# A change to a kernel

A Trainium2 kernel in Tile. Each change is traced through the code before it is run; then its result is given, and at the end why.

## The inputs

From the reference program:

~~~python
D_MODEL = 1024
BATCH = 1
SEQ = 512
DEPTH = 2
HEAD_DIM = 64
A_Q_HEADS = 8
A_KV_HEADS = 2
A_GROUP = A_Q_HEADS // A_KV_HEADS
WINDOW = 128
BLOCK = 128
B_HEADS = 8
A_WIDTH = A_Q_HEADS * HEAD_DIM
A_KV_WIDTH = A_KV_HEADS * HEAD_DIM
B_WIDTH = B_HEADS * HEAD_DIM
ATTN_WIDTH = A_WIDTH + B_WIDTH
ATTN_SPLITS = (A_WIDTH, A_KV_WIDTH, A_KV_WIDTH, B_WIDTH, B_WIDTH, B_WIDTH, B_HEADS, ATTN_WIDTH)
ATTN_IN = sum(ATTN_SPLITS)
REL_BUCKETS = 32
REL_MAX_EXACT = 16
REL_MAX_DIST = 128
LRU_WIDTH = D_MODEL
LRU_BLOCKS = 8
LRU_BLOCK_W = LRU_WIDTH // LRU_BLOCKS
CONV_WIDTH = 4
LRU_C = 8.0
N_ATTN_LAYERS = (DEPTH + 1) // 2
N_LRU_LAYERS = DEPTH // 2
EPS = 1e-6
NSA_HEADS = 8
NSA_GROUPS = 2
NSA_HPG = NSA_HEADS // NSA_GROUPS
CMP_LEN = 32
CMP_STRIDE = 16
CMP_HIDDEN = 256
SEL_BLK = 64
N_SEL = 16
WINDOW_2 = 512
DSA_HEADS = 8
DSA_KV_RANK = 128
IDX_HEADS = 8
IDX_DIM = 64
DSA_TOPK = 256
DIFF_HEADS = 8
DIFF_DIM = 64
D_FF = 4 * D_MODEL
NUM_BUCKETS = 32
MAX_DISTANCE = 128
def setup_inputs(seed=0):
    out = dict(first_inputs(seed))
    for name, value in second_inputs(seed + 1).items():
        if name != "x":
            out[name + "_2"] = value
    return out
def setup_inputs(seed=0):
    import zlib
    import numpy as np
    out = dict(_drawn_inputs(seed))
    spreads = {}
    factors = {'rel_bias': 8.0,
     'norm_g': 6.516,
     'ada_b': 2.855,
     'attn_sinks': 8.0,
     'attn_b_f': 3.394,
     'lru_conv_b': 4.838,
     'lru_b_a': 8.0,
     'lru_b_x': 8.0,
     'ada_b_2': 3.618,
     'nsa_pe_k_2': 8.0,
     'nsa_w1_k_2': 3.467,
     'nsa_w2_k_2': 3.543,
     'dsa_kv_norm_2': 8.0,
     'diff_subln_2': 8.0}
    for name, (base, spread) in spreads.items():
        noise = np.random.default_rng([zlib.crc32(name.encode()), seed]).standard_normal(out[name].shape)
        drawn = base * np.exp(spread * noise) if base else spread * noise
        out[name] = __import__('jax').numpy.asarray(drawn.astype(out[name].dtype))
    for name, factor in factors.items():
        out[name] = (out[name] * factor).astype(out[name].dtype)
    return out
~~~

## The kernel

This version passes the check below. Parts that the changes do not touch are left out, as marked.

~~~python
import math
from contextlib import ExitStack
import numpy as np
import concourse.bass as bass
import concourse.tile as tile
from concourse import mybir
from concourse._compat import with_exitstack
F32 = mybir.dt.float32
F32R = mybir.dt.float32r
AF = mybir.ActivationFunctionType
OP = mybir.AluOpType
AX = mybir.AxisListType
PSUM = bass.MemoryType.PSUM
DRAM = bass.MemoryType.DRAM
D = 1024
S = 512
KC = D // 128
NB = S // 128
BIG = 1e30
# ... lines 20 to 26 stand in the diff
RAW_W = 1040
def _t(a, n=128):
    return ((a, a + n),)
def _pair(base, j):
    return _t(base + j * 64, 64) + _t(base + (j + 4) * 64, 64)
def _weave(w, a):
    out, used = [], 0
    for i, x in enumerate(w):
        out.append(x)
        want = -(-(i + 1) * len(a) // len(w))
        out += a[used:want]
        used = want
    return out + a[used:]
def _ada_src(s):
    return (f"ada_w/{s}", 0) if s < 2 else (f"ada_w_2/{(s - 2) // 2}", 3 * D * (s % 2))
def _ada_cols(s):
    src, b = _ada_src(s)
    return [("c", src, _t(b + j * 128) + _t(b + D + j * 128), (s, j, k)) for j in range(KC) for k in range(2)]
def _ada_row(s):
    src, b = _ada_src(s)
    return [("r", src, _t(b + 2 * D + q * 256, 256), (s, q, k)) for q in range(4) for k in range(2)]
# ... lines 48 to 53 left out
def _out(src, k0, c, scale=None):
    return [("o", src, (k0 + g, half), scale) for half in range(2) for g in range(0, c, 2)]
def _mlp(l, s):
    items, k = [], 0
    for n, c in enumerate(MLP_CHUNKS):
        last = n == len(MLP_CHUNKS) - 1
        items += _cols(f"mlp_w1_2/{l}", 128 * k, c) + _out(f"mlp_w2_2/{l}", k, c, s if last else None)
        k += c
    return items
def _items():
# ... lines 64 to 67 left out
    for j in range(KC):
# ... lines 69 to 94 left out
def _width(it):
# ... lines 96 to 100 left out
    return {"w": KC, "k": 1}.get(kind, KC // 2) * sum(b - a for a, b in p)
ITEMS = _items()
# ... lines 103 to 105 left out
CSTS = [("ident", 128), ("ones", 128), ("tri", 128), ("cmask", 128), ("cm", 128)]
# ... lines 107 to 112 left out
VOFF, NV = _offsets(VECS)
ROFF, NR = _offsets(ROWS)
COFF, NCST = _offsets(CSTS)
def _bucket(n):
    n = np.maximum(n, 0)
    nf = np.maximum(n, 1).astype(np.float32)
    large = 16 + (np.log(nf / np.float32(16)) / np.float32(math.log(8.0)) * np.float32(16)).astype(np.int32)
    return np.where(n < 16, n, np.minimum(large, 31))
def _constants():
    p = np.arange(128)[:, None]
    c = np.zeros((128, NCST), np.float32)
    def put(n, a):
        o, w = COFF[n]
        c[:, o:o + w] = a.reshape(128, w)
    put("ident", np.eye(128))
    put("ones", np.ones((128, 128)))
    put("tri", (p <= np.arange(128)[None, :]))
    n = np.arange(32)[None, None, :]
# ... lines 131 to 145 stand in the diff
        name, l = src.split("/")
        return i[name][int(l)]
    swap = np.concatenate([np.r_[j * 64:j * 64 + 64, (j + 4) * 64:(j + 4) * 64 + 64] for j in range(4)] + [np.arange(512, 1024)])
    parts = []
    for kind, src, p, extra in ITEMS:
        if src == "uk_uv":
            a = np.concatenate([i["dsa_w_uk_2"][0].reshape(128, 512), i["dsa_w_uv_2"][0].reshape(128, 512)], axis=1)
        elif kind == "o":
            m = mat(src)
            if src.startswith(("attn", "ev")):
                m = m[swap]
            k, half = p
            a = m[k * 128:k * 128 + 256, half * 512:half * 512 + 512].reshape(2, 128, 512).transpose(1, 0, 2)
        elif kind == "n":
            a = mat(src)[p[0] * 128:(p[0] + p[1]) * 128].reshape(p[1], 128, extra).transpose(1, 0, 2)
        else:
            m = np.concatenate([mat(src)[:, a:b] for a, b in p], axis=1)
            a = m.reshape(KC, 128, m.shape[1]).transpose(1, 0, 2)
            if kind == "k":
                a = a[:, extra:extra + 1]
            elif kind != "w":
                k = extra if kind == "t" else extra[2]
                a = a[:, 4 * k:4 * k + 4]
        parts.append(a.reshape(128, -1))
    w = np.concatenate(parts, axis=1)
# ... lines 171 to 173 left out
    for s in range(6):
        b = i["ada_b"][s] if s < 2 else i["ada_b_2"][(s - 2) // 2][3 * D * (s % 2):]
        ab += [col(b[:D]), col(b[D:2 * D])]
        gate.append(b[2 * D:3 * D])
    def pe(a):
        return a[0].reshape(16, 2, 64).transpose(1, 2, 0).reshape(128, 16)
    vec = {"c": col(i["c"][0]), "c2": col(i["c_2"][0]), "ng": col(i["norm_g"].reshape(-1)), "adab": np.concatenate(ab, 1),
# ... lines 181 to 186 left out
    row = {"fg": i["final_g"], "lng": i["ln_g_2"], "lnb": i["ln_b_2"], "gate": np.concatenate(gate), "sink": i["attn_sinks"][0],
           "bf": i["attn_b_f"][0], "kvn": i["dsa_kv_norm_2"][0], "lam": i["diff_lam_2"][0]}
    cst, oh = _constants()
    return {
        "x": i["x"][0].reshape(NB, 128, D).transpose(1, 0, 2).reshape(128, NB * D),
        "wts": w,
        "vec": np.concatenate([vec[n] for n, _ in VECS], axis=1),
        "row": np.concatenate([row[n].reshape(-1) for n, _ in ROWS])[None, :],
        "tab": np.concatenate([i["rel_bias"], i["rel_bias_2"]], axis=1),
        "lruw": np.stack([i["lru_w_a"][0], i["lru_w_x"][0]]).transpose(2, 0, 1, 3).reshape(128, 2048),
        "cst": cst,
        "oh": oh,
    }
@with_exitstack
def tile_two_blocks(ctx: ExitStack, tc: tile.TileContext, A: dict, out: bass.AP, dbg=None):
    nc = tc.nc
    V, ACT, G, PE = nc.vector, nc.scalar, nc.gpsimd, nc.tensor
# ... lines 204 to 206 left out
    dr = ctx.enter_context(tc.tile_pool(name="dr", bufs=1, space=DRAM))
    count = [0]
    def tl(shape, tag, bufs=1, dt=F32):
        count[0] += 1
        return sb.tile(shape, dt, tag=tag, bufs=bufs, name=f"{tag}_{count[0]}")
    NPS = {"A": 4, "B": 2, "C": 2}
    def pt_(tag):
        count[0] += 1
        return pp.tile([128, 512], F32, tag=tag, bufs=NPS[tag], name=f"ps{tag}_{count[0]}")
    def buf(k, dt=F32):
        return tl([128, KC, S], f"P{k}", 1, dt)
    def new_h(k):
        return buf(k, F32R), buf(k + 1, F32R)
    def show(name, ap):
        if dbg is not None and name in dbg:
# ... lines 222 to 232 stand in the diff
    def cc(name):
        o, w = COFF[name]
        return cst[:, o:o + w]
    def row_ap(name, a, n, parts=128):
        o, w = ROFF[name]
        r = A["row"]
        return bass.AP(tensor=r.tensor, offset=r.offset + o + a, ap=[[0, parts], [1, n]])
    ident, ones, tri, cmask, cm = (cc(n) for n in ("ident", "ones", "tri", "cmask", "cm"))
    srow = tl([128, 8 + 8 + 128], "srow")
    sink, bfrow, kvn = srow[:, 0:8], srow[:, 8:16], srow[:, 16:144]
    half_neg = tl([128, 1], "expo")
    V.memset(half_neg, -0.5)
    mneg = tl([128, 1], "mneg")
    V.memset(mneg, -1.0 / D)
    def small(n, tag="sm", bufs=8):
        return tl([128, n], f"{tag}{n}", bufs)
    def rsqrt(o, v):
        n = v.shape[-1]
        G.tensor_tensor(o, v, half_neg.to_broadcast([128, n]) if n > 1 else half_neg, OP.pow)
    cact = tl([128, 16], "cact")
    cth = small(16)
    ACT.activation(cth, vc("c", 0, 16), AF.Tanh, scale=0.5)
    V.scalar_tensor_tensor(cact, cth, 1.0, vc("c", 0, 16), OP.add, OP.mult)
    V.tensor_scalar(cact, cact, 0.5, None, OP.mult)
    NRAW, NHI, LOOK = 3, 4, 2
    woff = [0]
    for it in ITEMS:
        woff.append(woff[-1] + _width(it))
    is_w = [it[0] in "wtok" for it in ITEMS]
    word, n = [], 0
# ... lines 263 to 269 stand in the diff
    NFIRST = 3 * KC
    first_raw = [tl([128, 4, 1024], f"P{k}") for k in (2, 3)]
    def room(i):
        n = 8 if i < NFIRST else NRAW
        return i - n < (0 if i < NFIRST else NFIRST) or done[i - n]
    def load():
        while st["loaded"] < len(ITEMS) and room(st["loaded"]):
            i = st["loaded"]
# ... lines 278 to 283 stand in the diff
        kind, src, p, s = ITEMS[i]
        if kind == "o" and s is not None:
            flush()
            f = slice(p[1] * 512, p[1] * 512 + 512)
            v = raw[i][:, :w].rearrange("p (k n) -> p k n", k=2)
            G.tensor_tensor(v, v, grow[s][:, None, f].to_broadcast([128, 2, 512]), OP.mult)
        h, l = tl([128, RAW_W], "whi", NHI, F32R), tl([128, RAW_W], "wlo", NHI, F32R)
        ACT.copy(h[:, :w], raw[i][:, :w])
        (G if kind == "k" else V).tensor_tensor(l[:, :w], raw[i][:, :w], h.bitcast(F32)[:, :w], OP.subtract)
        hl[i] = h, l
    def flush():
        while pend:
            pend.pop(0)()
    def ada(i):
        kind, src, p, (s, j, kh) = ITEMS[i]
        c0 = (0 if s < 2 else 8) + 4 * kh
        r = raw[i][:, :4 * 256].rearrange("p (k n) -> p k n", k=4)
        if kh == 0:
            while len(pend) >= 2:
                pend.pop(0)()
            st["acc"] = tl([128, 256], "adacc", 3)
        acc = st["acc"]
        for k in range(4):
# ... lines 307 to 336 stand in the diff
            w = _width(ITEMS[i])
            if is_w[i]:
                k = {"w": KC, "t": 4, "o": 2, "k": 6}[ITEMS[i][0]]
                self.h, self.l = (t[:, :w].rearrange("p (k n) -> p k n", k=k) for t in hl[i])
            else:
                self.h = raw[i][:, :w].rearrange("p (k n) -> p k n", k=ITEMS[i][2][1])
    def can(i):
        return not is_w[i] or word[i] < NHI or word[i] - NHI in released
    def process():
        i = st["proc"]
        load()
        assert st["loaded"] > i and can(i), (i, ITEMS[i])
        if ITEMS[i][0] in "cr":
            ada(i)
            done[i] = True
        else:
            if is_w[i]:
                split(i)
                done[i] = True
            ready.append(i)
# ... lines 357 to 363 stand in the diff
            process()
        w = Weight(ready.pop(0))
        ahead()
        return w
    def rel(w):
        if is_w[w.i]:
            released.add(word[w.i])
        else:
            done[w.i] = True
            load()
        ahead()
    def mm3(ps, lh, ll, rh, rl, start, stop):
        PE.matmul(ps, lh, rh, start=start, stop=False)
        PE.matmul(ps, lh, rl, start=False, stop=False)
        PE.matmul(ps, ll, rh, start=False, stop=stop)
    def fm_k(ps, w, h, k, t0=0, n=S):
        mm3(ps[:, t0:t0 + n], w.h[:, k, :], w.l[:, k, :], h[0][:, k, t0:t0 + n], h[1][:, k, t0:t0 + n], k == 0, k == KC - 1)
    def tm_half(ps, w, n, h, tb, kh):
        t = slice(tb * 128, tb * 128 + 128)
        for k in range(4):
            mm3(ps[:, :n], h[0][:, 4 * kh + k, t], h[1][:, 4 * kh + k, t], w.h[:, k, :n], w.l[:, k, :n],
                k + kh == 0, k + kh == 4)
    late, defer = [], []
    def run_late():
        while late:
            late.pop(0)()
    def run_deferred(n=None):
        for _ in range(len(defer) if n is None else n):
            defer.pop(0)()
    def fm_steps(h, ev):
        box = {}
        def a():
            n = len(defer)
            box["w"], box["ps"] = get(), pt_("A")
# ... lines 398 to 400 left out
        def b():
            for k in range(4, KC):
                fm_k(box["ps"], box["w"], h, k)
            rel(box["w"])
            late.append(lambda: ev(box["ps"]))
        return [a, b]
    def tm_steps(h, n, ev):
        box = {}
        def step(tb):
            def f():
                nd = len(defer)
                if tb == 0:
                    box["w"] = [get(), get()]
                ps = pt_("A")
                for kh in range(2):
                    tm_half(ps, box["w"][kh], n, h, tb, kh)
                    if tb == NB - 1:
                        rel(box["w"][kh])
                run_deferred(nd)
                late.append(lambda: ev(tb, ps))
# ... lines 421 to 429 left out
    def copy_to(dst, scale=None):
        def ev(ps):
            if scale is None:
                ACT.copy(dst, ps)
            else:
                ACT.mul(dst, ps, scale)
        return ev
    def rms(src, dst, eps):
        ss, v, rs = small(1), small(1), small(1)
        ACT.activation(dst, src, AF.Square, accum_out=ss)
        V.tensor_scalar(v, ss, 1.0 / D, eps, OP.mult, OP.add)
        rsqrt(rs, v)
        V.tensor_scalar(dst, src, rs, None, OP.mult)
    def layer_norm(src, sums):
        nm, ss, v, rs = small(1), small(1), small(1), small(1)
        V.scalar_tensor_tensor(nm, sums[:, 0:1], sums[:, 1:2], mneg, OP.add, OP.mult)
        junk = tl([128, D], "z", 4)
        ACT.activation(junk, src, AF.Square, bias=nm, accum_out=ss)
        V.tensor_scalar(v, ss, 1.0 / D, 1e-5, OP.mult, OP.add)
        rsqrt(rs, v)
        V.tensor_scalar(src, src, nm, rs, OP.add, OP.mult)
    def to_h(half, n, sc, bc, h):
        for b in range(4):
            ps = pt_("B")
            for q in range(2):
                for t in range(2):
                    PE.transpose(ps[:, q * 256 + t * 128:q * 256 + t * 128 + 128],
                                 n[:, 2 * half + t, (2 * b + q) * 128:(2 * b + q) * 128 + 128], ident)
            for q in range(2):
                c = 2 * b + q
                f = tl([128, 512], "h32", 3)
                t = slice(half * 256, half * 256 + 256)
                ACT.activation(f[:, :256], ps[:, q * 256:q * 256 + 256], AF.Identity, bias=bc[:, c:c + 1], scale=sc[:, c:c + 1])
                if q == 0:
                    V.tensor_copy(h[0][:, c, t], f[:, :256])
                else:
                    ACT.copy(h[0][:, c, t], f[:, :256])
                V.tensor_tensor(h[1][:, c, t], f[:, :256], h[0].bitcast(F32)[:, c, t], OP.subtract)
    def split_to(h, c, f):
        ACT.copy(h[0][:, c, :], f)
        V.tensor_tensor(h[1][:, c, :], f, h[0].bitcast(F32)[:, c, :], OP.subtract)
    def mod_cols(s, g, b=None):
        o, _ = VOFF["adab"]
        ab = vec[:, o + 16 * s:o + 16 * s + 16].rearrange("p (a b) -> p a b", a=2)
        t = tl([128, 2, 8], "adat", 2)
        V.tensor_tensor(t, ada_col[s], ab, OP.add)
        sc = tl([128, 2, 8], "modc", 2)
        V.tensor_scalar(sc[:, 1, :], t[:, 1, :], 1.0, None, OP.add)
        if b is None:
# ... lines 479 to 485 left out
    def opening(s, n, h, g, b, pieces):
        box = {}
        def a():
            flush()
            box["m"] = mod_cols(s, g, b)
            to_h(0, n, *box["m"], h)
        def rest():
            ws, pss = {}, {}
            for half in range(2):
# ... lines 495 to 497 left out
                while i < len(pieces):
                    if pieces[i][0] == "tm":
                        n_, e = pieces[i][1]
                        if half == 0:
                            ws[i] = [get(), get()]
                        for tb in (2 * half, 2 * half + 1):
                            ps = pt_("A")
                            for kh in range(2):
                                tm_half(ps, ws[i][kh], n_, h, tb, kh)
                                if tb == NB - 1:
                                    rel(ws[i][kh])
# ... lines 509 to 512 left out
                    if half == 0:
                        for j in js:
                            ws[j], pss[j] = get(), pt_("A")
                    for k in range(KC):
                        for j in js:
                            fm_k(pss[j], ws[j], h, k, half * 256, 256)
                    if half:
                        for j in js:
                            rel(ws[j])
# ... lines 522 to 524 left out
    def accumulate(s, tb, f, ps, alpha):
        flush()
        t = tl([128, 512], "h32", 3)
        V.tensor_tensor(t, ps, grow[s][:, f], OP.mult)
        if alpha is None:
# ... lines 530 to 532 left out
    def out_steps(s, y, k0, alpha):
        box = {}
        def step(half, tb):
            f, t = slice(half * 512, half * 512 + 512), slice(tb * 128, tb * 128 + 128)
            def go():
                if tb == 0:
                    box[half] = [get(), get()]
                ps = pt_("A")
                for k in range(4):
                    w = box[half][k // 2]
                    mm3(ps, y[0][:, k0 + k, t], y[1][:, k0 + k, t], w.h[:, k % 2, :], w.l[:, k % 2, :], k == 0, k == 3)
                    if tb == NB - 1 and k % 2:
                        rel(w)
                late.append(lambda: accumulate(s, tb, f, ps, alpha))
            return go
        return [step(half, tb) for half in range(2) for tb in range(NB)]
    def out_chunk(s, y, c, alpha):
        for half in range(2):
            pss = [pt_("A") for _ in range(NB)]
            for g in range(0, c, 2):
                w = get()
                for tb in range(NB):
                    t = slice(tb * 128, tb * 128 + 128)
                    for k in range(2):
                        mm3(pss[tb], y[0][:, g + k, t], y[1][:, g + k, t], w.h[:, k, :], w.l[:, k, :], g + k == 0, g + k == c - 1)
                rel(w)
            for tb in range(NB):
                accumulate(s, tb, slice(half * 512, half * 512 + 512), pss[tb], alpha)
    def out_last(y, k0, fin, mid=None):
        ws = [get() for _ in range(4)]
        for tb in range(NB):
            t = slice(tb * 128, tb * 128 + 128)
            sums = small(2)
            for half in range(2):
                f = slice(half * 512, half * 512 + 512)
                ps = pt_("A")
                for k in range(4):
                    w = ws[2 * half + k // 2]
                    mm3(ps, y[0][:, k0 + k, t], y[1][:, k0 + k, t], w.h[:, k % 2, :], w.l[:, k % 2, :], k == 0, k == 3)
                    if tb == NB - 1 and k % 2:
                        rel(w)
                V.tensor_tensor_reduce(x[:, tb, f], ps, x[:, tb, f], scale=1.0, scalar=0.0, op0=OP.add, op1=OP.add,
                                       accum_out=sums[:, half:half + 1])
                if tb == NB - 1 and half == 0 and mid is not None:
                    mid()
            fin(tb, sums)
    def row(name, k):
        t = tl([128, D], "bias", 2)
        G.dma_start(t, row_ap(name, k * D, D))
        return t
    def affine(g, b):
        for tb in range(NB):
# ... lines 585 to 616 stand in the diff
        total, taken = len(fill), 0
        def pop(upto):
            nonlocal taken
            while taken < min(upto, total):
                fill[taken]()
                taken += 1
        if units:
            units[0]["P"]()
        for i in range(n + 3):
            if i < n:
                units[i]["S"]()
            if 0 <= i - 2 < n:
                units[i - 2]["N"]()
            if i < n:
# ... lines 631 to 633 left out
            pop(total * (2 * i + 1) // (2 * n + 4))
# ... lines 635 to 637 left out
            pop(total * (2 * i + 2) // (2 * n + 4))
# ... lines 639 to 641 left out
        while taken < total:
            pop(taken + 1)
            run_late()
    def qk(ps, q, k):
        PE.matmul(ps, q, k, start=True, stop=True)
    def softmax_front(segs, z, ps, m, l):
        for i, g in enumerate(segs):
            c = slice(g["o"], g["o"] + g["n"])
            V.tensor_tensor_reduce(z[:, g["b"], c], ps[g["b"]][:, c], g["bias"], scale=1.0, scalar=g.get("init", 3e38),
                                   op0=OP.add, op1=OP.min, accum_out=m[:, i:i + 1])
        for i, g in enumerate(segs):
            c = slice(g["o"], g["o"] + g["n"])
            ACT.activation(z[:, g["b"], c], z[:, g["b"], c], AF.Exp, bias=m[:, i:i + 1], scale=-1.0, accum_out=l[:, i:i + 1])
    def transposes(z, b, lo, hi_, dst, eng):
        ps = pt_("B")
        for c in range(lo, hi_, 128):
            PE.transpose(ps[:, c:c + 128], z[:, b, c:c + 128], ident)
        (ACT.copy if eng else V.tensor_copy)(dst[:, b, lo:hi_], ps[:, lo:hi_])
    def unit(segs, pv_blocks, coef=None, before=None, sums=None, finish=None):
# ... lines 661 to 665 left out
        def s_():
            u["ps"] = [pt_("A"), pt_("A")]
            for g in segs:
                qk(u["ps"][g["b"]][:, g["o"]:g["o"] + g["n"]], g["q"], g["k"])
        def m_():
            u["m"], u["l"] = small(nseg, "sg"), small(nseg, "sg")
            softmax_front(segs, u["z"], u["ps"], u["m"], u["l"])
            if sums is not None:
                sums(segs, u["m"], u["l"])
        def n_():
            r = small(nseg, "sg")
            V.reciprocal(r, u["l"])
            if coef is not None:
                coef(segs, r)
            for i, g in enumerate(segs):
# ... lines 681 to 687 left out
        def v_():
            for b, c, v, o, start, stop in pv_blocks:
                PE.matmul(o(), v, u["pt"][:, b, c:c + 128], start=start, stop=stop)
            if finish is not None:
                finish()
        u.update(P=p_, S=s_, M=m_, N=n_, T=t_, V=v_)
# ... lines 694 to 697 left out
    def dense_unit(qbs, q, k, v, before, pvo, coef=None, first=True, last=True, finish=None):
        segs, blocks = [], []
        for b in range(2):
            o = 0
            for qb in qbs:
                n = (qb + 1) * 128
                segs.append(dict(b=b, o=o, n=n, q=q[halves(b), qb * 128:qb * 128 + 128], k=k[halves(b), 0:n], qb=qb))
                o += n
        for g in segs[:len(qbs)]:
            for kb in range(g["qb"] + 1):
                for b in range(2):
                    blocks.append((b, g["o"] + kb * 128, v(b, kb), pvo(b, g["qb"]), first and kb == 0, last and kb == g["qb"]))
        return unit(segs, blocks, coef, before, None, finish)
    pvs = {}
    def pv_out(j, b, qb):
        def o():
            if j not in pvs:
                pvs[j] = pt_("C")
            return pvs[j][halves(b), qb * 128:qb * 128 + 128]
        return o
    def causal_bias(ha, hb):
        bt = {}
        def before(z, segs):
            if not bt:
                bt[0] = bias_pair(ha, hb)
            for g in segs:
                g["bias"] = bt[0][:, g["b"], 512 - g["n"]:512]
        return before
    load()
    nst = tl([128, NB, D], "acc")
# ... lines 728 to 771 stand in the diff
    ee = tl([128, 6, S], "e")
# ... lines 773 to 779 stand in the diff
    bv = ac[:, 0:2, :].rearrange("p a b -> p (a b)").rearrange("p (t c) -> p t c", t=NB)
    avT = ac[:, 2, 0:512]
    V.tensor_copy(ak, first_ps[4])
    V.tensor_copy(avT, first_ps[5])
    def av_transpose():
        ps = pt_("B")
        for tb in range(NB):
            PE.transpose(ps[:, tb * 128:tb * 128 + 128], avT[:, tb * 128:tb * 128 + 128], ident)
        V.tensor_copy(av, ps.rearrange("p (a b) -> p a b", a=NB))
    defer.append(av_transpose)
    ftok = tl([128, NB, 8], "ftok")
    def ev_f(tb, ps):
        V.tensor_tensor(ftok[:, tb, :], ps[:, 0:8], bfrow, OP.add)
        ACT.copy(bv[:, tb, 0:252], ps[:, 8:260])
    def softplus_neg(o, v, n):
        t = tl([128, 512], "h32", 3)
# ... lines 796 to 810 left out
    frow = dr.tile([8, S], F32, name="frow")
    def forget_sums():
        softplus_neg(nlogf.rearrange("p a b -> p (a b)"), ftok.rearrange("p a b -> p (a b)"), 32)
        def sums():
            ps = pt_("B")
            for tb in range(NB):
                for t2 in range(tb + 1):
                    PE.matmul(ps[:, tb * 8:tb * 8 + 8], tri if t2 == tb else ones, nlogf[:, t2, :], start=t2 == 0, stop=t2 == tb)
            V.tensor_copy(nftot, ps[:, 0:32].rearrange("p (a b) -> p a b", a=NB))
            def rows():
                ps = pt_("B")
                for tb in range(NB):
                    PE.transpose(ps[0:8, tb * 128:tb * 128 + 128], nftot[:, tb, :], ident)
                fs = tl([8, S], "h32", 3)
                V.tensor_scalar(fs, ps[0:8, :], -1.0, None, OP.mult)
                G.dma_start(frow, fs)
            defer.append(rows)
        defer.append(sums)
    def silu_to(dst):
        def ev(ps):
            th = tl([128, 512], "h32", 3)
            ACT.activation(th, ps, AF.Tanh, scale=0.5)
            V.scalar_tensor_tensor(dst, th, 1.0, ps, OP.add, OP.mult)
        return ev
    def stage(j):
        def fin():
            ACT.copy(fa[:, j, :], pvs[j])
        return fin
    units = []
    for j in range(4):
        bt = {}
        def before(z, segs, j=j, bt=bt):
            if not bt:
                bt[0] = bias_pair(j, j + 4, 256)
            for g in segs:
                g["bias"] = bt[0][:, g["b"], 256 - g["n"]:256]
                g["init"] = nsink[:, j + 4 * g["b"]:j + 4 * g["b"] + 1]
        def sums(segs, m, l, j=j):
            es = small(4, "sg")
            for b in range(2):
                ACT.activation(es[:, 2 * b:2 * b + 2], m[:, 2 * b:2 * b + 2], AF.Exp, bias=sink[:, j + 4 * b:j + 4 * b + 1], scale=1.0)
            V.tensor_tensor(l, l, es, OP.add)
        for u2 in range(2):
            segs, blocks = [], []
            for b in range(2):
                for r in range(2):
                    qb = 2 * u2 + r
                    n = 256 if qb else 128
                    segs.append(dict(b=b, o=r * 256 + 256 - n, n=n, q=aq[halves(b), j, qb * 128:qb * 128 + 128],
                                     k=ak[halves(b), qb * 128 + 128 - n:qb * 128 + 128]))
            for r in range(2):
                qb = 2 * u2 + r
                kbs = [qb - 1, qb] if qb else [qb]
                for kb in kbs:
                    for b in range(2):
                        blocks.append((b, r * 256 + (kb - qb + 1) * 128, av[:, kb, 64 * b:64 * b + 64], pv_out(j, b, qb),
                                       kb == kbs[0], kb == qb))
            units.append(unit(segs, blocks, None, before, sums, stage(j) if u2 else None))
    fill = tm_steps(h, 260, ev_f)
    fill += tm_steps(h, 260, lambda tb, ps: ACT.copy(bv[:, tb, 252:512], ps[:, :260]))
    fill.append(forget_sums)
    for j in range(4):
        fill += fm_steps(h, copy_to(bk[:, j, :]))
# ... lines 874 to 880 stand in the diff
        def before(z, segs, j=j, fbt=fbt):
            if not fbt:
                t = tl([128, 2, 512], "bias", 2)
                G.dma_start(t, bass.AP(tensor=frow[0:1, :].tensor, offset=frow[0:1, :].offset + 2 * j * S,
                                       ap=[[0, 128], [S, 2], [1, S]]))
                fbt[0] = t
            for g in segs:
                b, o, n, qb = g["b"], g["o"], g["n"], g["qb"]
                G.tensor_scalar(z[:, b, o:o + n], fbt[0][:, b, :n], 1.0, nftot[:, qb, 2 * j + b:2 * j + b + 1], OP.mult, OP.add)
                G.tensor_tensor(z[:, b, o + n - 128:o + n], z[:, b, o + n - 128:o + n], cm, OP.add)
                g["bias"] = z[:, b, o:o + n]
        for qbs in QGROUPS:
            units.append(dense_unit(qbs, bq[:, j, :], bk[:, j, :], lambda b, kb, j=j: bv[:, kb, 128 * j + 64 * b:128 * j + 64 * b + 64],
# ... lines 894 to 896 left out
    def gated(c):
        def f():
            if not y:
                y.extend(new_h(0))
            t = tl([128, 512], "h32", 3)
# ... lines 902 to 905 left out
    for c in range(KC):
# ... lines 907 to 914 left out
    n1 = tl([128, NB, D], "acc")
    h = new_h(2)
    wax = [tl([128, 8, 128], "pt", 2) for _ in range(2)]
    for k in range(2):
        G.dma_start(wax[k].rearrange("p a b -> p (a b)"), A["lruw"][:, k * 1024:k * 1024 + 1024])
# ... lines 920 to 925 left out
    def lru_front(c):
        def ev(ps):
            if not L:
                L["hs"], t = buf(0), buf(1)
                L["a"], L["w"] = t[:, 0:4, :], t[:, 4:8, :]
                a = tl([128, NB, D], "acc")
                L["gx"] = a[:, 0:2, :].rearrange("p a b -> p (a b)").rearrange("p (t c) -> p t c", t=4)
            xp = tl([128, D], "z", 4)
            V.memset(xp[:, 0:3], 0.0)
            ACT.copy(xp[:, 3:515], ps)
            xc = tl([128, 512], "h32", 3)
# ... lines 937 to 939 left out
            def rest():
                pr, pi = pt_("B"), pt_("B")
                PE.matmul(pr, wax[0][:, c, :], xc, start=True, stop=True)
                PE.matmul(pi, wax[1][:, c, :], xc, start=True, stop=True)
                rt, t = xp[:, 512:1024], xp[:, 0:512]
                a, w, gx = (L[n][:, c % 4, :] for n in ("a", "w", "gx"))
                ACT.activation(rt, pr, AF.Tanh, bias=hb[:, c:c + 1], scale=0.5)
                it = tl([128, 512], "h32", 3)
                ACT.activation(it, pi, AF.Tanh, bias=hb[:, 8 + c:9 + c], scale=0.5)
                ACT.activation(t, rt, AF.Tanh, bias=sp4[:, c:c + 1], scale=sp4[:, c:c + 1])
                ACT.activation(a, rt, AF.Exp, bias=sp4[:, c:c + 1], scale=sp4[:, c:c + 1])
# ... lines 951 to 953 left out
            defer.append(rest)
        return ev
    def lru_scan(c4):
        def f():
            for c in range(c4, c4 + 4):
                ACT.activation(L["w"][:, c % 4, :], L["w"][:, c % 4, :], AF.Sqrt, scale=-0.25)
# ... lines 960 to 969 left out
    for c in range(2, KC):
# ... lines 971 to 976 left out
    def lru_gate(c):
        def ev(ps):
            th = tl([128, 512], "h32", 3)
            ACT.activation(th, ps, AF.Tanh, scale=0.5)
# ... lines 981 to 983 left out
    for c in range(KC):
# ... lines 985 to 989 left out
        if c == KC - 1:
            y = new_h(2)
            for k in range(KC - 1):
                split_to(y, k, L["hs"][:, k, :])
        run_late()
    split_to(y, KC - 1, L["hs"][:, KC - 1, :])
# ... lines 996 to 998 left out
    ee = tl([128, 6, S], "e")
# ... lines 1000 to 1003 left out
    def ev_first(tb, ps):
# ... lines 1005 to 1007 left out
        for q in range(2):
            ACT.copy(ik2[:, 0, 64 * q:64 * q + 64], ps[:, 0:64])
        V.tensor_scalar(iwt[:, tb, :], ps[:, 64:72], 8.0 ** -0.5 * 64.0 ** -0.5, None, OP.mult)
        ACT.activation(gt[:, tb, :], ps[:, 200:224], AF.Tanh, scale=0.5)
# ... lines 1012 to 1019 left out
        def tr():
            pb = pt_("B")
            for q in range(2):
                PE.transpose(pb[:, q * 128:q * 128 + 128], ik2[:, q, :], ident)
            ACT.copy(ikT[:, tb * 128:tb * 128 + 128], pb[:, 0:128])
            ACT.copy(ckT[:, tb * 128:tb * 128 + 128], pb[:, 128:256])
        defer.append(tr)
    def iq_to(j):
        def ev(ps):
            if not B2:
                B2["fa"], B2["fb"] = buf(2), buf(3)
            ACT.copy(B2["fb"][:, j, :], ps)
# ... lines 1032 to 1035 left out
    def rms_in_place(tb):
        ss, v, rs = small(1), small(1), small(1)
        junk = tl([128, D], "z", 4)
        ACT.activation(junk, x[:, tb, :], AF.Square, accum_out=ss)
        V.tensor_scalar(v, ss, 1.0 / D, 1e-6, OP.mult, OP.add)
# ... lines 1041 to 1051 left out
    ac = tl([128, NB, D], "acc")
# ... lines 1053 to 1056 left out
    def top_round(qb, last):
        def f():
# ... lines 1059 to 1061 left out
            if last:
                V.tensor_scalar(isc[qb], isc[qb], GONE, BIG, OP.not_equal, OP.mult)
        return f
    def index_steps():
        def step(qb, jp):
            n = 128 * qb + 128
            def f():
                pss = [pt_("A"), pt_("A")]
                for b in range(2):
                    qk(pss[b][:, :n], iq[halves(b), jp, qb * 128:qb * 128 + 128], ikT[halves(b), 0:n])
                def after():
                    for b in range(2):
                        t = tl([128, 512], "h32", 3)
# ... lines 1075 to 1080 left out
                    if jp == 3:
                        V.tensor_tensor(isc[qb][:, n - 128:n], isc[qb][:, n - 128:n], cm, OP.subtract)
                        for r in range(TOPK // 8):
                            rounds.append(top_round(qb, r == TOPK // 8 - 1))
                late.append(after)
            return f
        return [step(qb, jp) for qb in (3, 2, 1) for jp in range(4)]
    def top(n):
        for _ in range(min(n, len(rounds))):
            rounds.pop(0)()
    xw = {}
    def ev_window(name):
        def ev(ps):
            z = tl([128, 2, 512], "z", 4)
            for g in range(2):
                ACT.copy(z[0:64, g, :], ps[halves(g), :])
                V.tensor_copy(z[64:128, g, 0:511], ps[halves(g), 1:512])
            xw[name] = tl([128, 16, 2, NCMP], "pt", 2)
            for g in range(2):
                for a in range(2):
                    src = z[:, g, 16 * a:16 * a + 496].rearrange("p (n r t) -> p r n t", r=8, t=2)[:, :, :, 0]
                    G.tensor_tensor(xw[name][:, 8 * a:8 * a + 8, g, :], src,
# ... lines 1103 to 1105 left out
    for k, ev in enumerate((ev_window("k"), ev_window("v"), copy_to(ksT), copy_to(kwT))):
# ... lines 1107 to 1117 left out
    def compress(name):
        pss = [pt_("A"), pt_("A")]
        for q in range(4):
            w = get()
            for mt in range(2):
                for l in range(4):
                    lp = 4 * q + l
                    PE.matmul(pss[mt][:, 0:62], w.h[:, l, mt * 128:mt * 128 + 128],
                              xw[name][:, lp, :, :].rearrange("p g n -> p (g n)"), start=lp == 0, stop=lp == 15)
            rel(w)
            top(1)
        run_deferred()
        ut = tl([128, 512], "h32", 3)
# ... lines 1131 to 1136 left out
        ACT.activation(t, t, AF.Tanh, scale=math.sqrt(2.0 / math.pi))
        if name == "k":
            V.scalar_tensor_tensor(u, t, 1.0, u, OP.add, OP.mult)
            def fin():
                ps = pt_("C")
                for g in range(2):
                    for mt in range(2):
                        PE.matmul(ps[halves(g), 0:NCMP], vc("w2k", 64 * mt, 64), u[:, mt, g * NCMP:g * NCMP + NCMP],
                                  start=mt == 0, stop=mt == 1)
                V.tensor_scalar(kcT[:, 0:NCMP], ps[:, 0:NCMP], 0.5, None, OP.mult)
        else:
            hv = tl([128, 512], "h32", 3).rearrange("p (a b c d) -> p a b c d", a=2, b=2, c=4)
# ... lines 1149 to 1153 left out
            def fin():
                ps = pt_("C")
                for g in range(2):
                    for mt in range(2):
                        PE.matmul(ps[:, 64 * g:64 * g + 64], hv[:, mt, g].rearrange("p a b -> p (a b)"), vc("w2v", 64 * mt, 64),
                                  start=mt == 0, stop=mt == 1)
                V.tensor_scalar(vcr.rearrange("p a b -> p (a b)"), ps[:, 0:128], 0.5, None, OP.mult)
        defer.append(fin)
# ... lines 1162 to 1164 left out
    G.memset(bcm, BIG)
    for hp in range(4):
        t = bias_pair(8 + hp, 12 + hp)
        for b in range(2):
            for qb in range(NB):
                m = min(8 * qb + 7, NCMP)
                G.tensor_copy(bcm[:, qb, 4 * b + hp, 0:m], t[:, b, 415 - 128 * qb:415 - 128 * qb + 16 * (m - 1) + 1:16])
    def ev_v(tb, ps):
        ACT.copy(vs[:, tb, :], ps[:, 0:128])
        ACT.copy(vw[:, tb, :], ps[:, 128:256])
        top(1)
    run(tm_steps(h, 256, ev_v))
    wu = get()
    ukv = wu.h.rearrange("p k n -> p (k n)")
    for jp in range(4):
        ps = pt_("A")
        PE.matmul(ps, ukv[:, jp * 128:jp * 128 + 128], ckT, start=True, stop=True)
        ACT.copy(kh_[:, jp, :], ps)
    for tb in range(NB):
        ps = pt_("A")
        PE.matmul(ps, ckT[:, tb * 128:tb * 128 + 128], ukv[:, 512:1024], start=True, stop=True)
        ACT.copy(vh[:, tb, :], ps)
    rel(wu)
# ... lines 1188 to 1191 left out
    def compressed(qb):
        def f():
            t = slice(qb * 128, qb * 128 + 128)
            pss = [pt_("A"), pt_("A")]
# ... lines 1196 to 1198 left out
            def after():
# ... lines 1200 to 1208 left out
                ACT.activation(zf, zf, AF.Exp, scale=-1.0)
# ... lines 1210 to 1215 left out
                def fin():
                    pb = pt_("B")
                    for b in range(2):
                        PE.transpose(pb[:, b * 128:b * 128 + 128], zt[:, 0, b * 128:b * 128 + 128], ident)
                    ACT.copy(pct[:, :, t], pb[:, 0:256].rearrange("p (a b) -> p a b", a=2))
                defer.append(fin)
            late.append(after)
# ... lines 1223 to 1229 left out
    def finish_plain(c):
        def fin():
            if not y:
                y.extend(new_h(0))
            ACT.copy(y[0][:, c, :], pvs[c])
# ... lines 1235 to 1238 left out
    for hp in range(4):
        before = causal_bias(8 + hp, 12 + hp)
# ... lines 1241 to 1247 left out
        def tail(qbs, hp=hp):
            def f():
                for qb in qbs:
                    for b in range(2):
                        PE.matmul(pvs[hp][halves(b), qb * 128:qb * 128 + 128], vcr[32 * hp:32 * hp + 32, b, :],
# ... lines 1253 to 1257 left out
        for qbs in QGROUPS:
            units.append(dense_unit(qbs, nq[:, hp, :], ksT, lambda b, kb: vs[:, kb, 64 * b:64 * b + 64], before, pvo, coef(1), qbs == QGROUPS[0], False))
            units.append(dense_unit(qbs, nq[:, hp, :], kwT, lambda b, kb: vw[:, kb, 64 * b:64 * b + 64], before, pvo, coef(2), False, False,
                                    tail(qbs)))
    tops = []
    while rounds:
        tops.append(rounds.pop(0))
    pipeline(units, tops)
    units = []
    for j in range(4):
        bt = {}
        def before(z, segs, j=j, bt=bt):
            if not bt:
                bt[0] = bias_pair(16 + 2 * j, 17 + 2 * j)
            for g in segs:
                b, o, n, qb = g["b"], g["o"], g["n"], g["qb"]
                g["bias"] = bt[0][:, b, 512 - n:512]
                if qb:
                    G.tensor_tensor(z[:, b, o:o + n], g["bias"], isc[qb], OP.add)
# ... lines 1277 to 1328 left out
        run(tm_steps(h, 256, lambda tb, ps, j=j: (ACT.copy if tb % 2 else V.tensor_copy)(ac[:, tb, 256 * j:256 * j + 256], ps[:, :256])))
# ... lines 1330 to 1415 left out
        before = causal_bias(8 + 2 * hd, 9 + 2 * hd)
# ... lines 1417 to 1434 left out
        ACT.activation(junk, xt, AF.Square, bias=nm, accum_out=ss)
# ... lines 1436 to 1458 left out
~~~

## The check

Each version is built for the chip and then run in the instruction-level simulator with its race detector on. The run must end, and the outputs must be finite and agree with the reference within bounds. A version can fail by a data race, a semaphore race, a deadlock, NaN or inf, wrong values, a read of memory that it has not written, or a refusal by the build. The simulator fills memory that was never written with NaN and refuses most reads of bytes that still belong to an earlier tile. Tile gives a tile its slot at its first write; tiles of one tag take their slots in the order in which the code first writes them, while other ready work may be reordered; a deadlock over slots is found when the kernel is built.

## Change 1, to the kernel above

~~~diff
--- before.py
+++ after.py
@@ -20,7 +20,7 @@
 GONE = -3e38
 ALPHA = 4.0 ** 0.25
 LAMBDA_INIT = 0.8 - 0.6 * math.exp(-0.3)
-BL = 640
+BAND, BL = 384, 640
 NCMP = 31
 TOPK = 128
 MLP_CHUNKS = (8, 8, 8, 4, 4)
@@ -131,15 +131,11 @@
     d = 128 * np.arange(4)[None, :, None] + p[:, :, None] - 16 * n - 31
     put("cmask", ((d >= 0) & (n < NCMP)))
     put("cm", np.where(p < np.arange(128)[None, :], BIG, 0.0))
-    oh = np.zeros((33, 2 * BL), np.float32)
-    for k, (d, ok) in enumerate(((511 - np.arange(BL), None), (255 - np.arange(BL), 128))):
-        valid = (d >= 0) if ok is None else (d >= 0) & (d < ok)
-        b = _bucket(d)
-        for i in range(BL):
-            if valid[i]:
-                oh[b[i], k * BL + i] = -1.0
-            else:
-                oh[32, k * BL + i] = BIG
+    oh = np.zeros((33, BAND + BL), np.float32)
+    for o, d, valid in ((0, 255 - np.arange(BAND), lambda d: (d >= 0) & (d < 128)), (BAND, 511 - np.arange(BL), lambda d: d >= 0)):
+        v, b, i = valid(d), _bucket(d), np.arange(len(d))
+        oh[b[v], o + i[v]] = -1.0
+        oh[32, o + i[~v]] = BIG
     return c, oh
 def _arrays(i):
     def mat(src):
@@ -222,11 +218,12 @@
             nc.sync.dma_start(dbg[name], ap)
     vec = tl([128, NV], "vec")
     nc.sync.dma_start(vec, A["vec"])
-    cst = tl([128, NCST], "cst")
-    ACT.dma_start(cst, A["cst"])
-    x = tl([128, NB, D], "x")
-    for tb in range(NB):
-        ACT.dma_start(x[:, tb, :], A["x"][:, tb * D:(tb + 1) * D])
+    x, cst, tab = tl([128, NB, D], "x"), tl([128, NCST], "cst"), tl([33, 24], "tab")
+    erow = tl([128, 6, S], "e").rearrange("p a b -> p (a b)")
+    V.memset(tab, 1.0)
+    G.dma_start(tab[0:32, :], A["tab"])
+    G.dma_start(erow[0:33, 0:BAND + BL], A["oh"])
+    G.dma_start(cst, A["cst"])
     def vc(name, a=0, n=None):
         o, w = VOFF[name]
         return vec[:, o + a:o + (w if n is None else a + n)]
@@ -263,7 +260,7 @@
     for f in is_w:
         word.append(n)
         n += f
-    st = {"loaded": 0, "proc": 0, "acc": None, "adaps": "C"}
+    st = {"loaded": 0, "proc": 0, "acc": None, "go": False}
     raw, hl = {}, {}
     ready, released, done = [], set(), [False] * len(ITEMS)
     ada_col, grow, pend = {}, {}, []
@@ -278,6 +275,8 @@
             w = _width(ITEMS[i])
             raw[i] = first_raw[i // 4 % 2][:, i % 4, :] if i < NFIRST else tl([128, RAW_W], "wraw", NRAW)
             nc.sync.dma_start(raw[i][:, :w], A["wts"][:, woff[i]:woff[i] + w])
+            for tb in {0: (0,), 1: (1, 2, 3)}.get(i, ()):
+                nc.sync.dma_start(x[:, tb, :], A["x"][:, tb * D:(tb + 1) * D])
             st["loaded"] = i + 1
     def split(i):
         w = _width(ITEMS[i])
@@ -307,30 +306,41 @@
             if k + kh == 0:
                 V.tensor_scalar(acc, r[:, k, :], cact[:, c0:c0 + 1], None, OP.mult)
             else:
-                V.scalar_tensor_tensor(acc, r[:, k, :], cact[:, c0 + k:c0 + k + 1], acc, OP.mult, OP.add)
+                (G if kh else V).scalar_tensor_tensor(acc, r[:, k, :], cact[:, c0 + k:c0 + k + 1], acc, OP.mult, OP.add)
         if kh == 0:
             return
         if kind == "c":
-            if s > 0 and j == 0:
+            if j == 0:
                 ada_col[s] = tl([128, 2, 8], "adac", 4)
             def fin():
-                ps = pt_(st["adaps"])
+                ps = pt_("C")
                 for q in range(2):
                     PE.matmul(ps[:, q:q + 1], acc[:, q * 128:q * 128 + 128], ones[:, 0:1], start=True, stop=True)
-                if s == 0:
-                    first_cols(j, ps)
-                else:
-                    V.tensor_copy(ada_col[s][:, :, j], ps[:, 0:2])
+                V.tensor_copy(ada_col[s][:, :, j], ps[:, 0:2])
         else:
             if j == 0:
                 grow[s] = tl([128, D], "grow")
                 G.dma_start(grow[s], row_ap("gate", s * D, D))
             def fin():
-                ps = pt_(st["adaps"])
+                ps = pt_("C")
                 PE.matmul(ps[:, :256], ones, acc, start=True, stop=True)
                 g = grow[s][:, j * 256:j * 256 + 256]
                 V.scalar_tensor_tensor(g, ps[:, :256], 0.0 if s < 2 else 1.0, g, OP.add, OP.add)
         pend.append(fin)
+    def first_ada(accs):
+        i = st["proc"]
+        load()
+        for k in range(4):
+            for kh in range(2):
+                r = raw[i + kh][:, k * 256:k * 256 + 256]
+                if k == 0:
+                    V.tensor_scalar(accs[kh], r, cact[:, 4 * kh:4 * kh + 1], None, OP.mult)
+                else:
+                    V.scalar_tensor_tensor(accs[kh], r, cact[:, 4 * kh + k:4 * kh + k + 1], accs[kh], OP.mult, OP.add)
+        G.tensor_tensor(accs[0], accs[0], accs[1], OP.add)
+        done[i] = done[i + 1] = True
+        st["proc"] = i + 2
+        load()
     class Weight:
         def __init__(self, i):
             self.i = i
@@ -357,7 +367,7 @@
         st["proc"] = i + 1
         load()
     def ahead():
-        while st["proc"] < len(ITEMS) and len(ready) < LOOK and st["loaded"] > st["proc"] and can(st["proc"]):
+        while st["go"] and st["proc"] < len(ITEMS) and len(ready) < LOOK and st["loaded"] > st["proc"] and can(st["proc"]):
             process()
     def get():
         while not ready:
@@ -585,32 +595,29 @@
             G.tensor_tensor(x[:, tb, :], x[:, tb, :], g, OP.mult)
             if b is not None:
                 G.tensor_tensor(x[:, tb, :], x[:, tb, :], b, OP.add)
-    tab = tl([33, 24], "tab")
-    brow = dr.tile([24, BL], F32, name="brow")
+    brow = [dr.tile([8, BAND], F32, name="brow0"), dr.tile([16, BL], F32, name="brow1")]
+    brep = [dr.tile([8, 128, BAND], F32, name="brep0"), dr.tile([16, 128, BL], F32, name="brep1")]
     def bias_rows():
-        ohb = tl([128, 6, S], "e").rearrange("p a b -> p (a b)")
-        oh, bsb = ohb[0:33, 0:2 * BL], ohb[0:16, 2 * BL:4 * BL]
-        G.dma_start(oh, A["oh"])
+        oh, bsb = erow[0:33, 0:BAND + BL], erow[0:16, BAND + BL:2 * (BAND + BL)]
+        parts = []
+        for c0, n, o, w in ((0, 8, 0, BAND), (8, 16, BAND, 512), (8, 16, BAND + 512, BL - 512)):
+            ps = pt_("A")
+            PE.matmul(ps[:n, :w], tab[:, c0:c0 + n], oh[:, o:o + w], start=True, stop=True)
+            parts.append((bsb[:n, o:o + w], ps[:n, :w]))
         def rest():
-            for k, (c0, n) in enumerate(((8, 16), (0, 8))):
-                for a in range(0, BL, 512):
-                    w = min(512, BL - a)
-                    ps = pt_("B")
-                    PE.matmul(ps[:n, :w], tab[:, c0:c0 + n], oh[:, k * BL + a:k * BL + a + w], start=True, stop=True)
-                    ACT.copy(bsb[:n, k * BL + a:k * BL + a + w], ps[:n, :w])
-            G.dma_start(brow[0:8, :], bsb[:8, BL:])
-            G.dma_start(brow[8:24, :], bsb[:16, :BL])
-            replicate(0, 8)
+            for d, ps in parts:
+                ACT.copy(d, ps)
+            G.dma_start(brow[0], bsb[:8, :BAND])
+            G.dma_start(brow[1], bsb[:16, BAND:])
         return rest
-    brep = dr.tile([24, 128, BL], F32, name="brep")
-    r0 = brow[0:1, :]
-    def replicate(h0, n):
-        G.dma_start(brep[h0:h0 + n], bass.AP(tensor=r0.tensor, offset=r0.offset + h0 * BL, ap=[[BL, n], [0, 128], [1, BL]]))
+    def replicate(k):
+        r0, w = brow[k][0:1, :], (BAND, BL)[k]
+        G.dma_start(brep[k], bass.AP(tensor=r0.tensor, offset=r0.offset, ap=[[w, 8 + 8 * k], [0, 128], [1, w]]))
     def bias_pair(ha, hb, n=512):
         t = tl([128, 2, 512], "bias", 2)
         for k, h in enumerate((ha, hb)):
-            b = brep[h]
-            G.dma_start(t[:, k, :n], bass.AP(tensor=b.tensor, offset=b.offset + 127, ap=[[BL - 1, 128], [1, n]]))
+            b, w = (brep[0][h], BAND) if h < 8 else (brep[1][h - 8], BL)
+            G.dma_start(t[:, k, :n], bass.AP(tensor=b.tensor, offset=b.offset + 127, ap=[[w - 1, 128], [1, n]]))
         return t
     def pipeline(units, fill=(), need=None):
         fill, n = list(fill), len(units)
@@ -728,44 +735,47 @@
     col0, one_b = tl([128, 2, 8], "modc", 2), tl([128, 8], "adab1")
     o0 = VOFF["adab"][0]
     V.tensor_scalar(one_b, vec[:, o0 + 8:o0 + 16], 1.0, None, OP.add)
-    def first_cols(j, ps):
+    def first_cols(j, accs):
+        ps = pt_("B")
+        for q in range(2):
+            PE.matmul(ps[:, q:q + 1], accs[0][:, q * 128:q * 128 + 128], ones[:, 0:1], start=True, stop=True)
         V.tensor_tensor(col0[:, 0, j:j + 1], ps[:, 0:1], vec[:, o0 + j:o0 + j + 1], OP.add)
         V.scalar_tensor_tensor(col0[:, 1, j:j + 1], ps[:, 1:2], one_b[:, j:j + 1], vc("ng", j, 1), OP.add, OP.mult)
     h = new_h(0)
+    finish_bias = bias_rows()
     first_ps = [pt_("A") for _ in range(4)] + [pt_("C") for _ in range(2)]
-    st["adaps"] = "B"
-    def first_h(j):
-        ps = pt_("B")
-        for tb in range(NB):
-            PE.transpose(ps[:, tb * 128:tb * 128 + 128], nst[:, tb, j * 128:j * 128 + 128], ident)
-        f = tl([128, 512], "h32", 3)
-        ACT.activation(f, ps, AF.Identity, bias=col0[:, 0, j:j + 1], scale=col0[:, 1, j:j + 1])
-        return f
-    held, last = [], None
-    for j in range(KC + 2):
-        if 1 <= j <= KC:
-            flush()
-            f = first_h(j - 1)
+    def first_mm():
+        w, k = held.pop(0)
+        for t in range(6):
+            mm3(first_ps[t], w.h[:, t, :], w.l[:, t, :], h[0][:, k, :], h[1][:, k, :], k == 0, k == KC - 1)
+        rel(w)
+    held = []
+    for j in range(KC + 1):
+        if j:
+            ps = pt_("B")
+            for tb in range(NB):
+                PE.transpose(ps[:, tb * 128:tb * 128 + 128], nst[:, tb, j * 128 - 128:j * 128], ident)
+            if len(held) == 2:
+                first_mm()
+            first_cols(j - 1, accs)
+            f = tl([128, 512], "h32", 3)
+            ACT.activation(f, ps, AF.Identity, bias=col0[:, 0, j - 1:j], scale=col0[:, 1, j - 1:j])
+            held.append((get(), j - 1))
         if j < KC:
-            process()
-            process()
+            accs = [tl([128, 256], "adacc", 3) for _ in range(2)]
+            first_ada(accs)
         if j == 0:
             for tb in range(NB):
                 rms(x[:, tb, :], nst[:, tb, :], 1e-6)
             G.dma_start(srow, row_ap("sink", 0, 144))
-            V.memset(tab, 1.0)
-            G.dma_start(tab[0:32, :], A["tab"])
-            finish_bias = bias_rows()
-        if 1 <= j <= KC:
+            finish_bias()
+        if j:
             split_to(h, j - 1, f)
-            held.append(get())
-        if j == 3:
-            finish_bias()
-        if j >= 2:
-            w, k = held.pop(0), j - 2
-            for t in range(6):
-                mm3(first_ps[t], w.h[:, t, :], w.l[:, t, :], h[0][:, k, :], h[1][:, k, :], k == 0, k == KC - 1)
-            rel(w)
+        if j == 2:
+            replicate(0)
+    st["go"] = True
+    while held:
+        first_mm()
     nsink = tl([128, 8], "nsink")
     V.tensor_scalar(nsink, sink, -1.0, None, OP.mult)
     fa, fb = buf(2), buf(3)
@@ -773,7 +783,6 @@
     aq, bq = fa[:, 0:4, :], fa[:, 4:8, :]
     ak, bk, av = fb[:, 0, :], fb[:, 1:5, :], fb[:, 5, :].rearrange("p (a b) -> p a b", a=NB)
     gates = [ee[:, c, :] for c in range(6)] + [fb[:, 6, :], fb[:, 7, :]]
-    st["adaps"] = "C"
     for j in range(4):
         ACT.mul(aq[:, j, :], first_ps[j], -0.125)
     ac = tl([128, NB, D], "acc")
@@ -874,7 +883,7 @@
     for j in range(4):
         fill += fm_steps(h, copy_to(bq[:, j, :], -0.125))
     pipeline(units, fill)
-    replicate(8, 16)
+    replicate(1)
     units = []
     for j in range(4):
         fbt = {}
~~~

### Trace

1. Diff in order.
 - `BAND, BL = 384, 640`; `oh` becomes [33, 1024], band columns first.
 - `tab` and `erow` (tag "e") move to the top, beside `x` and `cst`. `tab`, `oh` and `cst` load on G. `x` loads on sync inside `load()`.
 - `st` loses "adaps" and gains "go".
 - `ada` runs its kh=1 chain on G, and every `fin` uses tag C. `first_ada` is new and takes two adacc tiles.
 - `ahead` is gated by `st["go"]`.
 - `brow` and `brep` become two DRAM tiles each. The bias matmuls move to tag A; `replicate(k)` and `bias_pair` are re-indexed.
 - The first loop is rewritten with `first_mm`, `held` and `first_cols(j, accs)`.
 - `replicate(1)` follows the first pipeline.

2. `oh`. Band columns 0..383 have d = 255-i, valid for 0 <= d < 128; columns 384..1023 have d = 511-i, valid for d >= 0. `oh[b[v], o + i[v]] = -1.0` pairs two vectors of equal length, and `oh[32, o + i[~v]] = BIG` fills the rest. Each column gets one nonzero row, as before. Bucket rows stay at or below 31.

3. Bias matmuls. The list gives (0,8,0,384), (8,16,384,512), (8,16,896,128), which cover columns 0..1023 once. Each output fits a bank of 512 fp32. `bsb` is `erow[0:16, 1024:2048]`, inside 3072 columns and disjoint from `oh`. Band heads use tab columns 0..7 (`rel_bias`) and the rest use 8..23, as the old pairing did. Row 32 of `tab` is 1.0 from the memset; rows 0..31 are written by the later DMA, ordered by the overlap. `brow[0]` takes 8x384 and `brow[1]` takes 16x640, matching their shapes.

4. Does `bias_pair` still read the right diagonal? Row p starts at 127 + p*(w-1), which is column 127-p of replica p. For the band, n=256: the largest column is 127+255=382, under 384. Distance is 255-(127-p+c) = 128+p-c, the wanted query-minus-key distance over two blocks. For w=640, 127+511=638, under 640. Heads below 8 come only from `bias_pair(j, j + 4, 256)`; the others run 8..23 and land at `brep[1][0..15]`. Indices hold.

5. Who fills `brep` before its reads? `finish_bias()` at j=0 writes both `brow` tiles. `replicate(0)` at j=2 writes all of `brep[0]`, read in the first pipeline. `replicate(1)` comes before the B units that read `brep[1]`. Source shapes are [8,128,384] and [16,128,640], equal to the destinations.

6. `x`. `load()` before `nst` runs i=0 (x block 0) and i=1 (blocks 1, 2, 3); both are within the eight items that `room` admits. `rms` reads x at j=0, afterwards. `cst` reaches `ident` and `ones` before any PE use through the tile dependency.

7. Tag A, four slots. Code order of first writes: three bias tiles, then four `first_ps` tiles at the first `first_mm` (j=3). The three tiles are read by `finish_bias()` at j=0. Could PE block with the readers behind it? The bias matmuls wait only on the memset of `tab` and on DMAs, and the ACT copies need nothing from `first_ps`. No cycle. The two C tiles of `first_ps` take both C slots from j=3.

8. Tag B, two slots. At iteration j the transpose tile takes one and `first_cols` takes the other. V reads the second and ACT then reads the first, needing `col0` from V. The next transposes need the slot V frees. PE passes from transposes through an optional `first_mm` to the cols matmuls with no wait on the current ACT read. Closed.

9. Items. The printed consumer treats s=0 as two "c" items and a "k" item per j, with NFIRST=24; the exact order sits in lines 64 to 94, which are left out and unchanged. With order c,c,k: j=0 `first_ada` uses items 0,1 and sets proc=2; j=1 `get()` splits item 2, then `first_ada` takes 3,4; j=4 gets 11 and takes 12,13; j=8 gets 23. `done` for 0 and 1 lets `load` bring in 8 and 9, so `loaded` stays ahead. The go gate keeps `get` from running past the item that `first_ada` expects.

10. `held`. j=1 holds k=0; j=2 holds 0,1; j=3 runs `first_mm` for k=0, then gets k=2; j=5 consumes k=2; j=8 consumes k=5 and holds 6,7. The final while runs 6 and 7. Chunk k of `h` was split at iteration k+1, before its `first_mm` at k+3; chunk 7 is split at j=8, before the while. At most two whi words are unreleased just after a get in this loop, under NHI=4.

11. adacc, three slots. j=0 takes two; at j=1 `first_cols(0, accs)` reads accs[0] before the name is rebound. The second tile of j=1 needs a slot from j=0, freed by the G add or by the matmul, both issued earlier. `first_ada` sums chunks 0..3 and 4..7 with cact columns k and 4+k, and the G add joins them: same total as the old chain. The last pair is read at j=8, before any later `ada`.

12. With tag C full, does a `fin` come before `first_ps[4]` and `first_ps[5]` are read? After `go`, the first `rel` runs `ahead` until `ready` holds 2. A `fin` is called only when `len(pend) >= 2` at a new kh=0 item. The woven list decides how many ada items fall there, in left-out lines. Even so, neither `first_mm` k=7 nor the two `V.tensor_copy` reads need a `fin` by data, so a cycle would need a `fin` written ahead of them. No cycle is shown. Removing "B" and the loop's `flush()` leaves nothing stranded, since `pend` is empty while `go` is False.

13. Engine legality. The G chain in `ada` reads raw, cact and acc, all SBUF; the Trainium skill page on PSUM bars GpSimd from PSUM only. It does not list `scalar_tensor_tensor` for GpSimd, so the builder's acceptance is a residual doubt. `first_cols` and the bias copies give V and ACT one PSUM operand each. The kh=1 chain follows V's kh=0 chain on the same `acc`, a dependency Tile orders.

14. Reuse of "e" and P2/P3. `ee` and `fa`/`fb` are written after the loop. Their slots wait for the `bsb` DMAs and for the last reads of `first_raw`. `tab` and `erow` keep their old sizes, so space does not grow.

15. The riskiest new access is the C-tag `fin` against `first_ps`: the `go` gate keeps it out of the first loop, and the `ak`/`avT` copies do not depend on it by data. The next is the item order assumed by `first_ada`, consistent with the printed counts. No printed line leads to a failure; the forecast is that it passes, with doubt left for the unseen item list and the G instruction.

Verdict before the run: it passes the check (chance of passing: 80 in 100).

### Result

The version was refused by the build.

~~~text
ValueError: I-549: Engine Pool is invalid for TensorScalarPtr instruction. Must be DVE. A scalar_tensor_tensor runs only on the Vector engine (DVE), and the compiler refuses the program. Use nc.vector.scalar_tensor_tensor
  line 384, in rel: ahead()
  line 371, in ahead: process()
  line 360, in process: ada(i)
  line 309, in ada: (G if kh else V).scalar_tensor_tensor(acc, r[:, k, :], cact[:, c0 + k:c0 + k + 1], acc, OP.mult, OP.add)
~~~

## Trying a fix

The message refuses `scalar_tensor_tensor` on Pool: a TensorScalarPtr of this form must run on DVE. Line 309, in `ada`, picks `G if kh else V`, so every kh=1 item issues it on G; change 1 set this off. Step 13 only left it as a doubt. Lines 384, 371 and 360 are the route: `rel`, `ahead`, `process`; the caller of `rel` is not shown. The repair has to multiply and accumulate on G with operations that G accepts. `split` already runs `G.tensor_tensor` in place on `raw` with a `to_broadcast` operand, so two such operations per chunk serve and need no new tile. Returning the chain to V would undo the change's line. Every other printed `scalar_tensor_tensor` is on V.

~~~diff
--- before.py
+++ after.py
@@ -306,6 +306,9 @@
             if k + kh == 0:
                 V.tensor_scalar(acc, r[:, k, :], cact[:, c0:c0 + 1], None, OP.mult)
+            elif kh:
+                G.tensor_tensor(r[:, k, :], r[:, k, :], cact[:, c0 + k:c0 + k + 1].to_broadcast([128, 256]), OP.mult)
+                G.tensor_tensor(acc, acc, r[:, k, :], OP.add)
             else:
-                (G if kh else V).scalar_tensor_tensor(acc, r[:, k, :], cact[:, c0 + k:c0 + k + 1], acc, OP.mult, OP.add)
+                V.scalar_tensor_tensor(acc, r[:, k, :], cact[:, c0 + k:c0 + k + 1], acc, OP.mult, OP.add)
         if kh == 0:
             return
~~~

G then runs only `tensor_tensor`, in forms printed elsewhere, and the products and sums stay the same. Each raw chunk is overwritten once, after its only use, so no space is added and the next load waits for the tile's last use. What remains is a fault that the refusal hid: the slots of tags C and adacc, or G's order between its DMAs and the chain. The code shows no cycle, so a pass is likely. Chance of passing: 80 in 100.

The patched version passed the check.

The run confirms that the build accepts the two G operations and the check passes; the patched version was not run on a chip. The patch cures the fault and keeps the kh=1 chain on G, at the price of two instructions per chunk and an overwritten `raw` tile. In the forecast, "G then runs only `tensor_tensor`" holds for this chain alone: elsewhere G also runs `tensor_scalar`, `memset`, `tensor_copy` and DMAs. Nor is a raw chunk overwritten "after its only use": the multiply itself overwrites it, and the add then reads the product there.

## Why change 1 failed

The rule that decides is the build's: a `scalar_tensor_tensor` runs only on the Vector engine, whichever memory its operands lie in. It comes from the message. Before the change the whole chain in `ada` was issued on V, which kept it legal. In the changed version `first_ada` also issues its `scalar_tensor_tensor` on V, with only a `tensor_tensor` on G, so the first loop is legal, and the fault shows only once `st["go"]` lets `ahead` reach `ada`.

On a chip. The build refuses this version, so no program exists and nothing reaches a chip.

The trace in hindsight. Step 13 went wrong. It named the right instruction and engine and called the builder's acceptance "a residual doubt", then let SBUF-only operands carry the verdict. Memory access was checked; whether Pool accepts the instruction was assumed. The printed code hinted at the limit: every other printed `scalar_tensor_tensor` is issued on V, and where G scales and adds, as in the forget-bias `before`, it uses `G.tensor_scalar` and `G.tensor_tensor`. The hint is not proof, but it pointed at the new pair of engine and instruction.

Step 15's "No printed line leads to a failure" is false: the refused line in `ada` is printed. The step ranked the C-tag `fin` and the item order as the riskiest, above this pair. The C-tag doubt of step 12 is no fault under the check: the patched version passes with the same `fin` and `first_ps` lines. Step 12 is also wrong that a `fin` is called only at a new kh=0 item: `flush()`, which `split`, `opening` and `accumulate` call, runs every pending `fin` too. Step 5 is right about the order, but the units built right after `replicate(1)` take their bias from `frow`; the first printed reads of `brep[1]` are the later `bias_pair(8 + hp, 12 + hp)` calls.

To carry over. When a change moves an instruction to another engine, check that this engine accepts that very instruction, not only that it can reach the operands; `scalar_tensor_tensor` is accepted on the Vector engine only, and on GpSimd the multiply and the add can be issued as separate instructions that it accepts, such as two `tensor_tensor`.
